# A change to a kernel

A Trainium2 kernel in raw Bass. Each change is traced through the code before it is run; then its result is given, and at the end why.

## The inputs

From the reference program:

~~~python
D_MODEL = 1024
BATCH = 1
SEQ = 512
DEPTH = 2
CHUNK = 64
NORM_EPS = 1e-6
L2_EPS = 1e-6
D_FF = 2816
MACARON_WEIGHT = 0.5
DN_HEADS = 4
DN_HEAD_DIM = 128
DN_WIDTH = DN_HEADS * DN_HEAD_DIM
CONV_K = 4
SWA_Q_HEADS = 8
SWA_KV_HEADS = 2
SWA_GROUP = SWA_Q_HEADS // SWA_KV_HEADS
SWA_HEAD_DIM = 64
SWA_Q_WIDTH = SWA_Q_HEADS * SWA_HEAD_DIM
SWA_KV_WIDTH = SWA_KV_HEADS * SWA_HEAD_DIM
SWA_WINDOW = 128
WINDOW_CHUNKS = SWA_WINDOW // CHUNK
ROPE_THETA = 10000.0
MIX_SPLIT_SIZES = (DN_WIDTH, DN_WIDTH, DN_WIDTH, DN_WIDTH, DN_HEADS, DN_HEADS,
                   SWA_Q_WIDTH, SWA_KV_WIDTH, SWA_KV_WIDTH, D_MODEL, D_MODEL)
MIX_IN_WIDTH = sum(MIX_SPLIT_SIZES)
kernel_name = "hybrid_gdn_swa_macaron_block"
_drawn_inputs = setup_inputs
def setup_inputs(seed: int = 0) -> dict:
    key = jax.random.key(seed)
    ks = jax.random.split(key, 24)
    f32 = jnp.float32
    def dense(k, fan_in, fan_out):
        return jax.random.normal(k, (DEPTH, fan_in, fan_out), f32) * fan_in ** -0.5
    def gain(k, n):
        return 1.0 + 0.02 * jax.random.normal(k, (DEPTH, n), f32)
    dt = jnp.exp(jax.random.uniform(ks[10], (DEPTH, DN_HEADS), f32, math.log(1e-3), math.log(1e-1)))
    return {
        "x": jax.random.normal(ks[0], (BATCH, SEQ, D_MODEL), f32),
        "ffn1_pre_norm": gain(ks[1], D_MODEL),
        "ffn1_w_in": dense(ks[2], D_MODEL, 2 * D_FF),
        "ffn1_w_out": dense(ks[3], D_FF, D_MODEL),
        "ffn1_post_norm": gain(ks[4], D_MODEL),
        "mix_pre_norm": gain(ks[5], D_MODEL),
        "mix_w_in": dense(ks[6], D_MODEL, MIX_IN_WIDTH),
        "dn_conv_w": jax.random.normal(ks[7], (DEPTH, CONV_K, 3 * DN_WIDTH), f32) * CONV_K ** -0.5,
        "dn_a_log": jnp.log(jax.random.uniform(ks[8], (DEPTH, DN_HEADS), f32, 1.0, 16.0)),
        "dn_dt_bias": dt + jnp.log(-jnp.expm1(-dt)),
        "dn_out_norm": gain(ks[9], DN_HEAD_DIM),
        "swa_sinks": jax.random.normal(ks[11], (DEPTH, SWA_Q_HEADS), f32),
        "w_branch_a": dense(ks[12], DN_WIDTH, D_MODEL),
        "w_branch_b": dense(ks[13], SWA_Q_WIDTH, D_MODEL),
        "mix_w_out": dense(ks[14], D_MODEL, D_MODEL),
        "mix_post_norm": gain(ks[15], D_MODEL),
        "ffn2_pre_norm": gain(ks[16], D_MODEL),
        "ffn2_w_in": dense(ks[17], D_MODEL, 2 * D_FF),
        "ffn2_w_out": dense(ks[18], D_FF, D_MODEL),
        "ffn2_post_norm": gain(ks[19], D_MODEL),
    }
def setup_inputs(seed=0):
    import zlib
    import numpy as np
    out = dict(_drawn_inputs(seed))
    spreads = {}
    factors = {'ffn1_post_norm': 2.955,
     'dn_out_norm': 8.839,
     'swa_sinks': 8.0,
     'ffn2_pre_norm': 4.145,
     'ffn2_post_norm': 16.281,
     'mix_post_norm': 3.0}
    for name, (base, spread) in spreads.items():
        noise = np.random.default_rng([zlib.crc32(name.encode()), seed]).standard_normal(out[name].shape)
        drawn = base * np.exp(spread * noise) if base else spread * noise
        out[name] = jnp.asarray(drawn.astype(out[name].dtype))
    for name, factor in factors.items():
        out[name] = (out[name] * factor).astype(out[name].dtype)
    return out
~~~

## The kernel

This version passes the check below. Parts that the changes do not touch are left out, as marked.

~~~python
import concourse.bass as bass
from concourse import mybir
from contextlib import ExitStack
DEPTH, SEQ, D, FF = 2, 512, 1024, 2816
P = 128
KT = D // P
FT = FF // P
TT = SEQ // P
CH = 64
NCH = SEQ // CH
H = 4
EPS = 1e-6
DK_SCALE = float(P) ** -0.5
SWA_SCALE = float(CH) ** -0.5
RING = 4
RAWS = 2
A_CHUNKS = (FT // 2) * (KT // 2)
B_CHUNKS = FT
M_CHUNKS = 56
LAST = 4
LAYER_CHUNKS = 2 * (A_CHUNKS + B_CHUNKS) + M_CHUNKS
CHUNK_A = (0, A_CHUNKS + B_CHUNKS + M_CHUNKS)
CHUNK_M = A_CHUNKS + B_CHUNKS
M_UNITS = 36 * 4 + 4 * 2 + 8 * 4 + 8
LAYER_UNITS = 2 * (4 * A_CHUNKS + B_CHUNKS) + M_UNITS
UNIT_A = (0, 4 * A_CHUNKS + B_CHUNKS + M_UNITS)
UNIT_M = 4 * A_CHUNKS + B_CHUNKS
FFN_TILES, M_TILES = 2 * FT, 16
LAYER_TILES = 2 * FFN_TILES + M_TILES
TILE_A = (0, FFN_TILES + M_TILES)
TILE_M = FFN_TILES
HALVES = range(16, 20)
def ends(L, n):
    return L == DEPTH - 1 and n == 2
def m_unit(j):
    return UNIT_M + (4 * j if j < 16 else 64 + 2 * (j - 16) if j < 20 else 72 + 4 * (j - 20) if j < 48 else 184 + (j - 48))
G_PRE = (0, 16, 8)
C_CONV = 24
C_ONORM = 72
C_ALOG, C_DT, C_SINK = 73, 77, 81
C_BA = 85
NPAR = C_BA + 64
K_ID, K_ONE, K_TRI, K_STRICT, K_ROT = (P * i for i in range(5))
# ... lines 44 to 46 left out
K_LEV = K_I8 + 8
LEVELS = (4, 5)
TOP = LEVELS[-1]
K_UP, K_BLK = K_LEV + 64 * len(LEVELS), K_LEV + 64 * len(LEVELS) + 64
NCONST = K_BLK + 64
SB = 16
# ... lines 53 to 103 left out
MIX_STEPS = mix_steps()
# ... lines 105 to 139 left out
def count_uses():
    seen, use = {b: 0 for b in (2, 3, 4, 5, 6, 7)}, {}
    for j in range(M_CHUNKS):
        for step in MIX_STEPS[j]:
            for b in banks_of(step):
                use[step, b] = seen[b]
                seen[b] += 1
    for h in range(1, 4):
        use[("lst", h), 5] = use[("lst", 0), 5]
    return use, seen
USE, USES = count_uses()
def block_cols(v, lev, odd):
    s = 1 << lev
    names = " ".join("pabcd"[:len(v.shape) - 1])
    w = v.rearrange(f"{names} (n o s) -> {names} n o s", o=2, s=s)
    return w[:, :, odd, :] if len(v.shape) == 2 else w[:, :, :, odd, :]
def half_cols(v, lev):
    return v.rearrange("p (c n s) -> p c n s", c=8, s=1 << lev)
class Signal:
    def __init__(self, handle, per, grant=0):
        self.h, self.per, self.grant = handle, per, grant
    def at(self, layer, n):
        return layer * self.per + (n + self.grant)
def trunk(nc, wstream, xin, par, gpost, consts, rope, out):
    f32, f32r = mybir.dt.float32, mybir.dt.float32r
    ALU, ACT, AX = mybir.AluOpType, mybir.ActivationFunctionType, mybir.AxisListType
    ctx = ExitStack()
    with ctx:
# ... lines 168 to 170 left out
        def at(name, shape, off, dt=f32):
            return nc.alloc_sbuf_tensor_at(name, shape, dt, offset=base + int(off))
        X_AT, HHI_AT, HLO_AT = 0, 16 * kb, 60 * kb
# ... lines 174 to 181 left out
        tmp = at("tmp", [P, 6, SEQ], 184 * kb)
# ... lines 183 to 185 left out
        def small(name, cols, dt=f32):
            off = free[0]
            free[0] += -(-cols // 8) * 32
            return at(name, [P, cols], off, dt)
# ... lines 190 to 193 left out
        ssx, msx, rx = small("ssx", 4), small("msx", 4), small("rx", 4)
        neghalf, half = small("neghalf", 4), small("half", 16)
# ... lines 196 to 211 left out
        Z = at("Z", [P, 16, CH], 48 * kb)
        S = at("S", [P, H, P], 48 * kb)
# ... lines 214 to 222 left out
        NN = at("NN", [P, 16, P], 60 * kb)
# ... lines 224 to 236 left out
        z = at("z", [P, H, SEQ], 144 * kb)
        gates = at("gates", [P, 16, SEQ], 72 * kb)
        yahi = at("yahi", [P, 4, SEQ], 24 * kb, f32r)
        yalo = at("yalo", [P, 4, SEQ], 32 * kb, f32r)
        ybhi = at("ybhi", [P, 4, SEQ], 8 * kb, f32r)
        yblo = at("yblo", [P, 4, SEQ], 40 * kb, f32r)
        m1 = [at("m1a", [P, 4, SEQ], 0), at("m1b", [P, 4, SEQ], 16 * kb)]
        ps = ctx.enter_context(nc.psum_tensor("ps", [P, 8 * SEQ], f32))
        def bank(b, lo=0, n=SEQ, p0=0, p1=P):
            return ps[p0:p1, b * SEQ + lo:b * SEQ + lo + n]
        x_home = nc.dram_tensor("x_home", [P, TT, D], f32).ap()
        dg_home = nc.dram_tensor("dg_home", [8, 16, SB, SB], f32).ap()
        sol_home = nc.dram_tensor("sol_home", [8, 16, SB, SB], f32).ap()
        def sem(name, per, grant=0):
            return Signal(ctx.enter_context(nc.semaphore(name)), per, grant)
        raw_ready = [sem(f"raw_ready{i}", LAYER_CHUNKS // RING * 16) for i in range(RING)]
        hi_done = sem("hi_done", LAYER_CHUNKS)
        split_done = sem("split_done", LAYER_CHUNKS, 4)
        gemm_done = sem("gemm_done", LAYER_UNITS, 16)
        tile_read = sem("tile_read", LAYER_TILES, 8)
        par_in, con_in = sem("par_in", 0), sem("con_in", 0)
        id_in, g_in = sem("id_in", 0), sem("g_in", 48)
        x_in = [sem(f"x_in{i}", 0) for i in range(TT)]
        prepared = sem("prepared", 0)
        y_done = sem("y_done", 9)
        ysq_done = sem("ysq_done", 12)
        msy_done = sem("msy_done", 12)
        ry_done = sem("ry_done", 12)
        yg_done = sem("yg_done", 24)
        x_new = sem("x_new", 24)
        xsq_done = sem("xsq_done", 12, 4)
        msx_done = sem("msx_done", 12, 4)
        rx_done = sem("rx_done", 12, 4)
        xs_done = sem("xs_done", 24, 8)
        turned = sem("turned", 24, 8)
        u_hi = sem("u_hi", 48, 16)
        u_lo = sem("u_lo", 48, 16)
        m_read = sem("m_read", 38)
        ff_tanh = sem("ff_tanh", 2 * FT)
        h_hi = sem("h_hi", 2 * FT)
        h_lo = sem("h_lo", 2 * FT)
        dve_link = sem("dve_link", DVE_LINKS)
        act_link = sem("act_link", ACT_LINKS)
        pool_link = sem("pool_link", POOL_LINKS)
        pe_begun, pool_begun = sem("pe_begun", 0), sem("pool_begun", 0)
        misc = {b: sem(f"misc{b}", USES[b]) for b in USES}
        misc_out = {b: sem(f"misc_out{b}", USES[b], 1) for b in USES}
        x_out = sem("x_out", 16)
        x_back = sem("x_back", 16)
# ... lines 286 to 341 left out
        def chunks(v):
            return v.rearrange("p (n c) -> p n c", c=CH)
        def attn_in(i):
            return sq[:, :, i, :] if i < 4 else chunks(sk[:, :])
        def many(v, n):
            return v.rearrange("p (a c) -> p a c", a=1).to_broadcast([P, n, 64])
        def pc(layer, col, n=1):
            return prm[:, bass.ds(layer * NPAR + col, n)]
        def tile_pair(t):
            return ps[:, t * D:(t + 1) * D]
        def slot_of(t, half):
            return tmp[:, 2 * (t % 2) + half, :]
        def turned_at(h, k, lo=0, n=2 * P):
            return bank(4 * h + 2 * (k // 4) + k % 2, (k % 4) // 2 * 2 * P + lo, n)
        def stage_gain(st, L, k):
            return pc(L, G_PRE[st] + k)
# ... lines 358 to 371 left out
            def load(L, c, s, cols=1024):
                s = (s + 3) % RING
                sp.wait_ge(split_done.h, split_done.at(L, c + 3 - RAWS + 1))
                sp.dma_start(raw[:, s % RAWS, 0:cols], wstream[L * LAYER_CHUNKS + (c + 3)][:, 0:cols]).then_inc(raw_ready[s].h, 16)
            def ffn(L, f):
                with sp.Fori(0, FT // 2) as it:
                    for s in range(4):
                        load(L, it * 4 + (CHUNK_A[f] + s), CHUNK_A[f] + s)
                for i in range(B_CHUNKS - 3 * ends(L, 2 * f)):
                    load(L, CHUNK_A[f] + A_CHUNKS + i, CHUNK_A[f] + A_CHUNKS + i)
# ... lines 382 to 407 left out
        def _(pe):
            pe.sem_inc(gemm_done.h, 16)
            def mm3(o, s, w, bhi, blo, first, last):
                lh, ll = whi[:, s, w * P:(w + 1) * P], wlo[:, s, w * P:(w + 1) * P]
                pe.matmul(o, lh, bhi, start=first, stop=False)
                pe.matmul(o, lh, blo, start=False, stop=False)
                return pe.matmul(o, ll, bhi, start=False, stop=last)
            def turn_tile(L, st, t):
                h, lo = t // 2, t % 2 * P
                for half in range(2):
                    pe.wait_ge(xs_done.h, xs_done.at(L, 8 * (st - 1) + 2 * t + half + 1))
                    if t % 2 == 0 and half == 0 and (L or st):
                        pe.wait_ge(yg_done.h, yg_done.at(L, 8 * (st - 1) + 4 * h + 4))
                    for q in range(4):
                        last = pe.transpose(turned_at(h, 4 * half + q, lo, P), slot_of(t, half)[:, q * P:(q + 1) * P], ident)
                    last.then_inc(turned.h, 1)
# ... lines 424 to 441 left out
            def out_stage(L, n, c, kn, shi, slo, before):
                def part(k, t):
                    s, tok = (c + k) % RING, slice(t * P, (t + 1) * P)
                    for half in range(2):
                        o, w = bank(2 * t + half), slice(half * SEQ, half * SEQ + SEQ)
                        if k == 0:
                            before(0, 2 * t + half)
                        pe.matmul(o, shi[:, k, tok], whi[:, s, w], start=k == 0, stop=False)
                        pe.matmul(o, shi[:, k, tok], wlo[:, s, w], start=False, stop=False)
                        last = pe.matmul(o, slo[:, k, tok], whi[:, s, w], start=False, stop=k == kn - 1)
                    return last
                for k in range(kn - LAST):
                    pe.wait_ge(split_done.h, split_done.at(L, c + k + 1))
                    before(k, None)
                    for t in (2, 3, 0, 1):
                        last = part(k, t)
                    last.then_inc(gemm_done.h, 1)
                end = range(kn - LAST, kn)
                for t in range(2):
                    for k in end:
                        if t == 0:
                            pe.wait_ge(split_done.h, split_done.at(L, c + k + 1))
                            before(k, None)
                        last = part(k, t)
                    last.then_inc(y_done.h, 1)
                part(end[0], 2)
                part(end[0], 3).then_inc(gemm_done.h, 1)
                for k in end[1:]:
                    last = part(k, 2)
                last.then_inc(y_done.h, 1)
                if not ends(L, n):
                    turn_tile(L, n + 1, 0)
                for k in end[1:]:
                    last = part(k, 3)
                    last.then_inc(gemm_done.h, 1)
                    if k == end[1] and not ends(L, n):
                        turn_tile(L, n + 1, 1)
            def chunk(L, c, s, outs, ks, bhi, blo, k0, kn, before=None):
                pe.wait_ge(split_done.h, split_done.at(L, c + 1))
                for m, o in enumerate(outs):
                    if before is not None:
                        before(m)
                    for i, k in enumerate(ks):
                        last = mm3(o, s, i * len(outs) + m, bhi[:, k, :], blo[:, k, :], k == k0, k == kn - 1)
                    last.then_inc(gemm_done.h, 1)
            def ffn(L, f):
                def group_in(it, odd):
                    for s in range(4):
                        def before(m, s=s):
                            if s == 0 and not (isinstance(it, int) and it == 1):
                                pe.wait_ge(tile_read.h, tile_read.at(L, it * 4 + (TILE_A[f] - 8 + m + 1)))
                        chunk(L, it * 4 + (CHUNK_A[f] + s), (CHUNK_A[f] + s) % RING, [bank(4 * odd + m) for m in range(4)],
                              (2 * s, 2 * s + 1), uhi, ulo, 0, KT, before)
                def before_out(k, b):
                    if b is None:
                        pe.wait_ge(h_lo.h, h_lo.at(L, f * FT + k + 1))
                    else:
                        pe.wait_ge(tile_read.h, tile_read.at(L, TILE_A[f] + (36 + b - 4 if b >= 4 else 40 + b) + 1))
                first_group(L, 2 * f, CHUNK_A[f])
                group_in(1, 1)
                group_in(2, 0)
                with pe.Fori(3, FT // 2 - 1, 2) as it:
                    group_in(it, 1)
                    group_in(it + 1, 0)
                out_stage(L, 2 * f, CHUNK_A[f] + A_CHUNKS, FT, hhi, hlo, before_out)
            def use(L, step, b):
                pe.wait_ge(misc_out[b].h, misc_out[b].at(L, USE[step, b]))
            def done(ins, b):
                ins.then_inc(misc[b].h, 1)
            def free_of_waits():
                pe.sem_inc(pe_begun.h, 1)
            def mixer(L):
                def got(step, b):
                    pe.wait_ge(misc_out[b].h, misc_out[b].at(L, USE[step, b] + 1))
                def half(v, a, i):
                    return v[CH * a:CH * a + CH, i, :]
                def do(step):
# ... lines 519 to 693 left out
                    elif k == "sv":
# ... lines 695 to 703 left out
                        for h in range(H):
                            last = pe.matmul(bank(4, h * P, P), Zf[:, 4 * t + h, :], vtm[:, t, h, :], start=True, stop=t == 0)
                            if t:
                                last = pe.matmul(bank(4, h * P, P), wneg[:, h, P * t:P * t + P], S[:, h, :], start=False, stop=True)
                        done(last, 4)
                    elif k == "so":
                        t = step[1]
                        if t:
                            use(L, step, 7)
                            free_of_waits()
                            for h in range(H):
                                last = pe.matmul(bank(7, h * P, P), kq[:, 1, h, P * t:P * t + P], S[:, h, :], start=True, stop=True)
                            done(last, 7)
                        use(L, step, 6)
# ... lines 718 to 720 left out
                        for h in range(H):
                            last = pe.matmul(bank(6, h * P, P), attnT[:, 4 * t + h, :], vn[:, h, :], start=True, stop=True)
                        done(last, 6)
                        if t < TT - 1:
                            use(L, step, 4)
                            for h in range(H):
                                last = pe.matmul(bank(4, h * P, P), ktl[:, t, h, :], vn[:, h, :], start=True, stop=True)
                            done(last, 4)
                    elif k == "otr":
# ... lines 730 to 742 left out
                        def before(m, i=i, g0=g0):
                            if i == 0:
                                prev = (g0 + m - 4 if g0 <= 16 else 14 + m if g0 == 18 and m > 1 else 16 + m if g0 == 18 else g0 + m - 4)
                                pe.wait_ge(m_read.h, m_read.at(L, prev + 1))
                                if g0 == 18 and m > 1:
                                    pe.wait_ge(misc_out[m].h, misc_out[m].at(L, USES[m]))
                        chunk(L, c, c % RING, [bank(m) for m in range(nt)], (2 * i, 2 * i + 1), uhi, ulo, 0, KT, before)
                    elif j >= 40:
                        grp, i = (j - 40) // 2, j % 2
                        y = (ybhi, yblo) if grp < 2 else (yahi, yalo)
                        def before(m, grp=grp, i=i):
                            if i == 0 and grp == 0:
                                pe.wait_ge(m_read.h, m_read.at(L, 34 + m + 1))
                            elif i == 0:
                                pe.wait_ge(tile_read.h, tile_read.at(L, TILE_M + 4 * grp + m - 4 + 1))
                            if m == 0 and grp % 2 == 0:
                                pe.wait_ge(ys_lo.h, ys_lo.at(L, 4 * (grp // 2) + 2 * i + 2))
                        chunk(L, c, c % RING, [bank(m) for m in range(4)], (2 * i, 2 * i + 1), *y, 0, 4, before)
                    for step in MIX_STEPS[j]:
                        do(step)
                def before_out(k, b):
                    if b is None:
                        pe.wait_ge(mg_lo.h, mg_lo.at(L, k + 1))
                    elif b >= 4:
                        pe.wait_ge(misc_out[b].h, misc_out[b].at(L, USES[b]))
                    else:
                        pe.wait_ge(tile_read.h, tile_read.at(L, TILE_M + 12 + b + 1))
                out_stage(L, 1, CHUNK_M + 48, KT, uhi, ulo, before_out)
            pe.wait_ge(id_in.h, 16)
            turn_tile(0, 0, 0)
            turn_tile(0, 0, 1)
            for L in range(DEPTH):
                ffn(L, 0)
                mixer(L)
                ffn(L, 1)
        @block.scalar
        def _(act):
            def split(s, slot_free, cols=1024):
                act.wait_ge(raw_ready[s].h, slot_free[0])
                act.wait_ge(gemm_done.h, slot_free[1])
                act.activation(whi[:, s, 0:cols], raw[:, s % RAWS, 0:cols], ACT.Copy).then_inc(hi_done.h, 1)
            def turn(L, c4):
                return L * (LAYER_CHUNKS // RING * 16) + c4
            linked = [0]
            def link(L, ins):
                linked[0] += 1
                ins.then_inc(act_link.h, 1)
                act.wait_ge(act_link.h, act_link.at(L, linked[0]))
            squares = [0]
            def y_square(L, n, t, unit):
                if t < 3:
                    act.wait_ge(y_done.h, y_done.at(L, 3 * n + t + 1))
                else:
                    act.wait_ge(gemm_done.h, gemm_done.at(L, unit + LAST))
                if t:
                    act.wait_ge(ysq_done.h, ysq_done.at(L, 4 * n + t))
                act.activation(junk[:, 0, :], tile_pair(t), ACT.Square, accum_out=ssy[:, t:t + 1]).then_inc(ysq_done.h, 1)
            def x_square(L, st, t):
                if L or st:
                    act.wait_ge(x_new.h, x_new.at(L, 8 * (st - 1) + 2 * t + 2))
                else:
                    act.wait_ge(x_in[t].h, 16)
                if t:
                    act.wait_ge(xsq_done.h, xsq_done.at(L, 4 * (st - 1) + t))
                act.activation(junk[:, 1, :], x[:, t, :], ACT.Square, accum_out=ssx[:, t:t + 1]).then_inc(xsq_done.h, 1)
            def x_scale(L, st, t):
                act.wait_ge(rx_done.h, rx_done.at(L, 4 * (st - 1) + t + 1))
                if t >= 2:
                    act.wait_ge(turned.h, turned.at(L, 8 * (st - 1) + 2 * (t - 2) + 2))
                for half in range(2):
                    act.activation(slot_of(t, half), x[:, t, half * SEQ:(half + 1) * SEQ], ACT.Copy, scale=rx[:, t:t + 1]) \
                       .then_inc(xs_done.h, 1)
            def u_round(L, st, h):
                for k in range(KT):
                    act.wait_ge(turned.h, turned.at(L, 8 * (st - 1) + 4 * h + 3 + k // 4))
                    if k >= 2:
                        act.wait_ge(u_lo.h, u_lo.at(L, 16 * (st - 1) + 8 * h + k - 1))
                    act.activation(uhi[:, k, 2 * P * h:2 * P * h + 2 * P], turned_at(h, k), ACT.Copy, scale=stage_gain(st, L, k)) \
                       .then_inc(u_hi.h, 1)
            def next_split(L, c, q, unit):
                split((c + q) % RING, (turn(L, 16 * ((c + q) // RING + 1)), gemm_done.at(L, unit + q + 1)))
            def boundary(L, n, c, unit):
                if ends(L, n):
                    for t in range(TT):
                        y_square(L, n, t, unit)
                    return
                L1, st = (L, n + 1) if n < 2 else (L + 1, 0)
                y_square(L, n, 0, unit)
                x_square(L1, st, 0)
                y_square(L, n, 1, unit)
                next_split(L, c, 0, unit)
                x_square(L1, st, 1)
                x_scale(L1, st, 0)
                y_square(L, n, 2, unit)
                x_scale(L1, st, 1)
                u_round(L1, st, 0)
                next_split(L, c, 1, unit)
                y_square(L, n, 3, unit)
                next_split(L, c, 2, unit)
                x_square(L1, st, 2)
                next_split(L, c, 3, unit)
                x_scale(L1, st, 2)
                x_square(L1, st, 3)
                x_scale(L1, st, 3)
                u_round(L1, st, 1)
            def group_out(L, f, it, odd):
                for i in range(2):
                    act.wait_ge(gemm_done.h, gemm_done.at(L, it * 16 + (UNIT_A[f] + 12 + 2 * i + 1)))
                    act.activation(tmp[:, 4 + i, :], bank(4 * odd + 2 * i), ACT.Tanh, scale=0.5).then_inc(ff_tanh.h, 1)
                for i in range(2):
                    act.wait_ge(tile_read.h, tile_read.at(L, it * 4 + (TILE_A[f] + 2 * i + 2)))
                    act.activation(hhi[:, bass.ds(it * 2 + i, 1), :].rearrange("p a s -> p (a s)") if not isinstance(it, int)
                                   else hhi[:, 2 * it + i, :], tmp[:, 2 + i, :], ACT.Copy, scale=0.5).then_inc(h_hi.h, 1)
            def ffn(L, f):
                def slot(it, s):
                    c = CHUNK_A[f] + s + 3
                    split(c % RING, (turn(L, it * 16 + 16 * (c // RING + 1)), gemm_done.at(L, it * 16 + (UNIT_A[f] + 4 * s))))
                def group(it, odd):
                    for s in range(4):
                        slot(it, s)
                    group_out(L, f, it, odd)
                for s in range(1, 4):
                    slot(0, s)
                group_out(L, f, 0, 0)
                group(1, 1)
                group(2, 0)
                with act.Fori(3, FT // 2 - 1, 2) as it:
                    group(it, 1)
                    group(it + 1, 0)
                ub = UNIT_A[f] + 4 * A_CHUNKS
                for i in range(B_CHUNKS - 3):
                    c = CHUNK_A[f] + A_CHUNKS + i + 3
                    split(c % RING, (turn(L, 16 * (c // RING + 1)), gemm_done.at(L, ub + i)))
                    if i == 10 and f == 0:
                        act.activation(bab[:, :].rearrange("p (k c) -> p k c", c=16)[:, :, 0:8], pc(L, C_BA, 64).rearrange("p (k c) -> p k c", c=8),
                                       ACT.Copy).then_inc(ba_hi.h, 1)
                boundary(L, 2 * f, CHUNK_A[f] + A_CHUNKS + B_CHUNKS, ub + B_CHUNKS - LAST)
            def mixer(L):
                def ready(step, b):
                    act.wait_ge(misc[b].h, misc[b].at(L, USE[step, b] + 1))
                def do(step):
# ... lines 884 to 902 left out
                    elif k == "conv":
# ... lines 904 to 906 left out
                        if i >= 2:
                            act.wait_ge(silu_done.h, silu_done.at(L, i - 1))
                        act.activation(tmp[:, 4 + i % 2, :], cv[:, h, 0:SEQ], ACT.Copy, scale=pc(L, C_CONV + 4 * i)).then_inc(tap0.h, 1)
                    elif k == "silu":
                        i = step[1]
                        act.wait_ge(conv_done.h, conv_done.at(L, i + 1))
                        act.activation(tmp[:, i % 2, :], tmp[:, 4 + i % 2, :], ACT.Tanh, scale=0.5).then_inc(c_tanh.h, 1)
                    elif k == "gprep":
                        act.activation(ealog[:, :], pc(L, C_ALOG, 4), ACT.Exp).then_inc(ea_done.h, 1)
# ... lines 916 to 947 left out
                    elif k == "lst":
# ... lines 949 to 952 left out
                        if h >= 2:
                            act.wait_ge(l_stat.h, l_stat.at(L, h - 1))
                        act.activation(tmp[:, 2 + h % 2, :], kq[:, 1, h, :], ACT.Square).then_inc(l_sq.h, 1)
                    elif k == "invp":
                        i, lev, b = step[1], step[2], banks_of(step)[0]
# ... lines 958 to 1017 left out
                    elif k == "so":
                        t = step[1]
                        if t:
                            ready(step, 7)
                            for h in range(H):
                                last = act.activation(tmp[:, 2, h * P:(h + 1) * P], bank(7, h * P, P), ACT.Copy,
                                                      scale=exs[:, 4 * t + h:4 * t + h + 1])
                            last.then_inc(misc_out[7].h, 1)
# ... lines 1026 to 1028 left out
                        for h in range(H):
                            last = act.activation(tmp[:, 3, h * P:(h + 1) * P], o[:, t, h, :], ACT.Square,
                                                  accum_out=sso[:, 4 * t + h:4 * t + h + 1])
                        last.then_inc(sso_done.h, 1)
                    elif k == "zsilu":
                        i = step[1]
                        act.wait_ge(m_read.h, m_read.at(L, 18 + i + 1))
                        if i >= 2:
                            act.wait_ge(z_done.h, z_done.at(L, i - 1))
                        act.activation(tmp[:, i % 2, :], z[:, i, :], ACT.Tanh, scale=0.5).then_inc(z_tanh.h, 1)
                    elif k == "ybs":
                        t = step[1]
# ... lines 1041 to 1045 left out
                        if h == 0:
                            act.wait_ge(misc_out[4].h, misc_out[4].at(L, USE[("otr", TT - 1), 4] + 1))
                        act.activation(yahi[:, h, :].rearrange("p (t c) -> p t c", c=P), o[:, :, h, :], ACT.Copy, scale=0.5).then_inc(ys_hi.h, 1)
                    elif k == "evac" and step[1] >= 46:
                        i = step[1] - 46
                        act.wait_ge(mg_done.h, mg_done.at(L, i + 1))
                        act.activation(uhi[:, i, :], tmp[:, 4 + i % 2, :], ACT.Copy, scale=0.5).then_inc(mg_hi.h, 1)
                for j in range(1, 48):
                    c = CHUNK_M + j + 3
                    split(c % RING, (turn(L, 16 * (c // RING + 1)), gemm_done.at(L, m_unit(j))), 512 if j + 3 in HALVES else 1024)
                    for step in MIX_STEPS[j]:
                        do(step)
                for j in range(48, M_CHUNKS - 3):
                    c = CHUNK_M + j + 3
                    split(c % RING, (turn(L, 16 * (c // RING + 1)), gemm_done.at(L, m_unit(j))))
                boundary(L, 1, CHUNK_M + M_CHUNKS, m_unit(M_CHUNKS - LAST))
            def first_split(q):
                act.wait_ge(raw_ready[q].h, 16)
                if q >= RAWS:
                    act.wait_ge(split_done.h, split_done.at(0, q - RAWS + 1))
                act.activation(whi[:, q, :], raw[:, q % RAWS, :], ACT.Copy).then_inc(hi_done.h, 1)
            act.wait_ge(par_in.h, 16)
            x_square(0, 0, 0)
            x_square(0, 0, 1)
            x_scale(0, 0, 0)
            first_split(0)
            x_scale(0, 0, 1)
            u_round(0, 0, 0)
            first_split(1)
            x_square(0, 0, 2)
            first_split(2)
            x_square(0, 0, 3)
            x_scale(0, 0, 2)
            first_split(3)
            x_scale(0, 0, 3)
            u_round(0, 0, 1)
            for L in range(DEPTH):
                linked[0] = 0
                ffn(L, 0)
                mixer(L)
                ffn(L, 1)
                assert linked[0] == ACT_LINKS, f"ACT_LINKS {linked[0]}"
        @block.vector
        def _(dve):
            dve.sem_inc(split_done.h, 4)
            dve.sem_inc(tile_read.h, 8)
            for b in USES:
                dve.sem_inc(misc_out[b].h, 1)
            linked = [0]
            def link(L, ins):
                linked[0] += 1
                ins.then_inc(dve_link.h, 1)
                dve.wait_ge(dve_link.h, dve_link.at(L, linked[0]))
            def split(L, c, s, cols=1024):
                dve.wait_ge(hi_done.h, hi_done.at(L, c + 1))
                dve.tensor_tensor(wlo[:, s, 0:cols], raw[:, s % RAWS, 0:cols], whi[:, s, 0:cols].bitcast(f32), ALU.subtract) \
                   .then_inc(split_done.h, 1)
            def y_mean(L, n, t):
                w = 1.0 if n == 1 else 4.0
                dve.wait_ge(ysq_done.h, ysq_done.at(L, 4 * n + t + 1))
                dve.tensor_scalar(msy[:, t:t + 1], ssy[:, t:t + 1], w / D, w * EPS, ALU.mult, ALU.add).then_inc(msy_done.h, 1)
            def y_gain(L, n, t):
                if t == 0:
                    dve.wait_ge(g_in.h, g_in.at(L, 16 * (n + 1)))
                if t >= 2 and not ends(L, n):
                    dve.wait_ge(turned.h, turned.at(L, 8 * n + 2 * (t - 2) + 2))
                for half in range(2):
                    if t >= 2 and ends(L, n):
                        dve.wait_ge(x_new.h, x_new.at(L, 8 * n + 2 * (t - 2) + half + 1))
                    dve.tensor_tensor(slot_of(t, half), bank(2 * t + half), gain[:, half * SEQ:(half + 1) * SEQ], ALU.mult).then_inc(yg_done.h, 1)
            def x_add(L, n, t):
                dve.wait_ge(ry_done.h, ry_done.at(L, 4 * n + t + 1))
                if n == 1 and t == 0:
                    dve.wait_ge(x_back.h, x_back.at(L, 16))
                for half in range(2):
                    dve.wait_ge(yg_done.h, yg_done.at(L, 8 * n + 2 * t + half + 1))
                    xt = x[:, t, half * SEQ:(half + 1) * SEQ]
                    dve.scalar_tensor_tensor(xt, slot_of(t, half), ry[:, t:t + 1], xt, ALU.mult, ALU.add).then_inc(x_new.h, 1)
            def x_mean(L, st, t):
                dve.wait_ge(xsq_done.h, xsq_done.at(L, 4 * (st - 1) + t + 1))
                dve.tensor_scalar(msx[:, t:t + 1], ssx[:, t:t + 1], 1.0 / D, EPS, ALU.mult, ALU.add).then_inc(msx_done.h, 1)
            def u_rest(L, st, h):
                for k in range(KT):
                    c = slice(2 * P * h, 2 * P * h + 2 * P)
                    dve.wait_ge(u_hi.h, u_hi.at(L, 16 * (st - 1) + 8 * h + k + 1))
                    dve.scalar_tensor_tensor(ulo[:, k, c], turned_at(h, k), stage_gain(st, L, k), uhi[:, k, c].bitcast(f32), ALU.mult,
                                             ALU.subtract).then_inc(u_lo.h, 1)
            def boundary(L, n, c):
                if ends(L, n):
                    for t in range(TT):
                        y_mean(L, n, t)
                        y_gain(L, n, t)
                        x_add(L, n, t)
                    return
                L1, st = (L, n + 1) if n < 2 else (L + 1, 0)
                y_mean(L, n, 0)
                y_gain(L, n, 0)
                x_add(L, n, 0)
                y_mean(L, n, 1)
                y_gain(L, n, 1)
                x_mean(L1, st, 0)
                x_add(L, n, 1)
                split(L, c, c % RING)
                x_mean(L1, st, 1)
                y_mean(L, n, 2)
                y_gain(L, n, 2)
                u_rest(L1, st, 0)
                split(L, c + 1, (c + 1) % RING)
                x_add(L, n, 2)
                y_mean(L, n, 3)
                split(L, c + 2, (c + 2) % RING)
                x_mean(L1, st, 2)
                y_gain(L, n, 3)
                x_add(L, n, 3)
                split(L, c + 3, (c + 3) % RING)
                x_mean(L1, st, 3)
                u_rest(L1, st, 1)
            def group_out(L, f, it, odd):
                for i in range(2):
                    dve.wait_ge(ff_tanh.h, ff_tanh.at(L, it * 2 + (f * FT + i + 1)))
                    dve.scalar_tensor_tensor(tmp[:, i, :], tmp[:, 4 + i, :], 1.0, bank(4 * odd + 2 * i), ALU.add, ALU.mult).then_inc(tile_read.h, 1)
                    dve.wait_ge(gemm_done.h, gemm_done.at(L, it * 16 + (UNIT_A[f] + 12 + 2 * i + 2)))
                    dve.wait_ge(tile_read.h, tile_read.at(L, it * 4 + (TILE_A[f] + 2 * i + 1)))
                    dve.tensor_tensor(tmp[:, 2 + i, :], tmp[:, i, :], bank(4 * odd + 2 * i + 1), ALU.mult).then_inc(tile_read.h, 1)
                for i in range(2):
                    dve.wait_ge(h_hi.h, h_hi.at(L, it * 2 + (f * FT + i + 1)))
# ... lines 1172 to 1176 left out
            def ffn(L, f):
                def group(it, odd):
                    for s in range(4):
                        split(L, it * 4 + (CHUNK_A[f] + s + 3), (CHUNK_A[f] + s + 3) % RING)
                    group_out(L, f, it, odd)
                for s in range(1, 4):
                    split(L, CHUNK_A[f] + s + 3, (CHUNK_A[f] + s + 3) % RING)
                group_out(L, f, 0, 0)
                group(1, 1)
                group(2, 0)
                with dve.Fori(3, FT // 2 - 1, 2) as it:
                    group(it, 1)
                    group(it + 1, 0)
                for i in range(B_CHUNKS - 3):
                    c = CHUNK_A[f] + A_CHUNKS + i + 3
                    split(L, c, c % RING)
                    if i == 10 and f == 0:
                        dve.wait_ge(ba_hi.h, ba_hi.at(L, 1))
                        both = bab[:, :].rearrange("p (k c) -> p k c", c=16)
                        dve.tensor_tensor(both[:, :, 8:16], pc(L, C_BA, 64).rearrange("p (k c) -> p k c", c=8), both[:, :, 0:8].bitcast(f32),
                                          ALU.subtract).then_inc(ba_lo.h, 1)
                boundary(L, 2 * f, CHUNK_A[f] + A_CHUNKS + B_CHUNKS)
            def mixer(L):
                def ready(step, b):
                    dve.wait_ge(misc[b].h, misc[b].at(L, USE[step, b] + 1))
                def got(step, b):
                    dve.wait_ge(misc_out[b].h, misc_out[b].at(L, USE[step, b] + 1))
                def cols(v, lo, n, w, p0=0, p1=P):
                    return v[p0:p1, lo:lo + n].rearrange("p (a c) -> p a c", c=1).to_broadcast([p1 - p0, n, w])
                def do(step):
                    k = step[0]
                    if k == "ba":
                        ready(step, 5)
                        dve.tensor_copy(tmp[0:16, 2, :], bank(5, 0, SEQ, 0, 16)).then_inc(misc_out[5].h, 1)
                    elif k == "bat":
                        ready(step, 5)
# ... lines 1213 to 1231 left out
                    elif k == "evac" and step[1] >= 38:
# ... lines 1233 to 1242 left out
                        else:
# ... lines 1244 to 1248 left out
                            dve.wait_ge(tile_read.h, tile_read.at(L, TILE_M + 8 + i + 1))
                            dve.tensor_tensor(tmp[:, 4 + i % 2, :], tmp[:, 4 + i % 2, :], m1[i // 4][:, i % 4, :], ALU.add).then_inc(mg_done.h, 1)
                            dve.wait_ge(mg_hi.h, mg_hi.at(L, i + 1))
                            dve.scalar_tensor_tensor(ulo[:, i, :], tmp[:, 4 + i % 2, :], 0.5, uhi[:, i, :].bitcast(f32), ALU.mult,
# ... lines 1253 to 1315 left out
                    elif k == "solve":
                        dve.wait_ge(tri_in.h, tri_in.at(L, 16))
                        dve.wait_ge(sol_init.h, sol_init.at(L, 1))
                        X = sol[:, 0:SB * SB].rearrange("p (i j) -> p i j", j=SB)
# ... lines 1320 to 1353 left out
                    elif k == "rope":
# ... lines 1355 to 1359 left out
                        if i < 4:
                            dve.tensor_tensor(attn_in(i), chunks(tmp[:, 2 + i % 2, :]), chunks(tmp[:, i % 2, :]), ALU.add).then_inc(roped.h, 1)
                        else:
                            dve.tensor_tensor(skz[0:CH, 0, :], tmp[0:CH, 2, :], tmp[0:CH, 0, :], ALU.add)
                            dve.tensor_tensor(skz[CH:P, 1, :], tmp[CH:P, 2, :], tmp[CH:P, 0, :], ALU.add).then_inc(roped.h, 1)
                        dve.wait_ge(roped.h, roped.at(L, i + 1))
                        dve.sem_inc(misc_out[b].h, 1)
# ... lines 1367 to 1388 left out
                    elif k == "so":
# ... lines 1390 to 1406 left out
                        else:
                            got(step, 7)
                            dve.tensor_tensor(o[:, t, :, :], src, tmp[:, 2, :].rearrange("p (h d) -> p h d", d=P), ALU.add) \
                               .then_inc(misc_out[6].h, 1)
                    elif k == "on":
# ... lines 1412 to 1424 left out
                                                 z[:, :, t * P:(t + 1) * P], ALU.mult, ALU.mult).then_inc(misc_out[4].h, 1)
                    elif k == "zsilu":
                        i = step[1]
                        dve.wait_ge(z_tanh.h, z_tanh.at(L, i + 1))
                        dve.scalar_tensor_tensor(z[:, i, :], tmp[:, i % 2, :], 1.0, z[:, i, :], ALU.add, ALU.mult).then_inc(z_done.h, 1)
                    elif k == "ybs":
                        t = step[1]
                        dve.wait_ge(ys_hi.h, ys_hi.at(L, t + 1))
                        dve.tensor_tensor(yblo[:, t, :], yb[:, t, :], ybhi[:, t, :].bitcast(f32), ALU.subtract).then_inc(ys_lo.h, 1)
                    elif k == "yas":
                        h = step[1]
                        dve.wait_ge(ys_hi.h, ys_hi.at(L, 4 + h + 1))
                        dve.scalar_tensor_tensor(yalo[:, h, :].rearrange("p (t c) -> p t c", c=P), o[:, :, h, :], 0.5,
                                                 yahi[:, h, :].rearrange("p (t c) -> p t c", c=P).bitcast(f32), ALU.mult, ALU.subtract) \
                           .then_inc(ys_lo.h, 1)
                for j in range(1, 48):
                    c = CHUNK_M + j + 3
                    split(L, c, c % RING, 512 if j + 3 in HALVES else 1024)
                    for step in MIX_STEPS[j]:
                        do(step)
                for j in range(48, M_CHUNKS - 3):
                    c = CHUNK_M + j + 3
                    split(L, c, c % RING)
                boundary(L, 1, CHUNK_M + M_CHUNKS)
            dve.wait_ge(par_in.h, 16)
            x_mean(0, 0, 0)
            x_mean(0, 0, 1)
            split(0, 0, 0)
            u_rest(0, 0, 0)
            split(0, 1, 1)
            x_mean(0, 0, 2)
            split(0, 2, 2)
            x_mean(0, 0, 3)
            split(0, 3, 3)
            u_rest(0, 0, 1)
            dve.wait_ge(con_in.h, 16)
            for L in range(DEPTH):
                linked[0] = 0
                ffn(L, 0)
                mixer(L)
                ffn(L, 1)
                assert linked[0] == DVE_LINKS, f"DVE_LINKS {linked[0]}"
        @block.gpsimd
        def _(pool):
            pool.memset(neghalf[:, :], -0.5)
            pool.memset(half[:, :], 0.5).then_inc(prepared.h, 1)
            pool.wait_ge(prepared.h, 1)
            linked = [0]
            def y_power(L, n, t):
                pool.wait_ge(msy_done.h, msy_done.at(L, 4 * n + t + 1))
                pool.tensor_tensor(ry[:, t:t + 1], msy[:, t:t + 1], neghalf[:, 0:1], ALU.pow).then_inc(ry_done.h, 1)
            def x_power(L, st, t):
                pool.wait_ge(msx_done.h, msx_done.at(L, 4 * (st - 1) + t + 1))
                pool.tensor_tensor(rx[:, t:t + 1], msx[:, t:t + 1], neghalf[:, 0:1], ALU.pow).then_inc(rx_done.h, 1)
            def boundary(L, n):
                if ends(L, n):
                    for t in range(TT):
                        y_power(L, n, t)
                    return
                L1, st = (L, n + 1) if n < 2 else (L + 1, 0)
                for what, t in ((y_power, 0), (y_power, 1), (x_power, 0), (x_power, 1), (y_power, 2), (y_power, 3), (x_power, 2), (x_power, 3)):
                    if what is y_power:
                        y_power(L, n, t)
                    else:
                        x_power(L1, st, t)
            def load_gain(L, n):
                pool.dma_start(gain[:, :], gpost[3 * L + n]).then_inc(g_in.h, 16)
            def mixer(L):
                def do(step):
# ... lines 1494 to 1550 left out
                    elif k == "rope":
                        i = step[1]
                        if i == 0:
                            pool.wait_ge(rope_in.h, rope_in.at(L, 16))
                            pool.wait_ge(silu_done.h, silu_done.at(L, 12))
                        if i >= 2:
                            pool.wait_ge(roped.h, roped.at(L, i - 1))
                        pool.wait_ge(m_read.h, m_read.at(L, (12 + i if i < 4 else 16) + 1))
                        pool.tensor_tensor(chunks(tmp[:, i % 2, :]), attn_in(i), chunks(rcs[:, 0, :]), ALU.mult).then_inc(rot_cos.h, 1)
                pool.wait_ge(u_lo.h, u_lo.at(L, 16))
                pool.sem_inc(pool_begun.h, 1)
                pool.dma_start(x_home, x[:, :, :]).then_inc(x_out.h, 16)
                pool.dma_start(rcs[:, :, :], rope).then_inc(rope_in.h, 16)
                pool.memset(cv[:, :, 0:3], 0.0).then_inc(pad_zero.h, 1)
                pool.memset(attnT[:, :, 0:CH], 0.0).then_inc(a_zero.h, 1)
                pool.memset(skz[:, :, :], 0.0).then_inc(skz_zero.h, 1)
                for j in range(M_CHUNKS):
                    for step in MIX_STEPS[j]:
                        do(step)
                    if j == 47:
                        pool.wait_ge(mg_done.h, mg_done.at(L, 8))
                        pool.wait_ge(gemm_done.h, gemm_done.at(L, m_unit(44)))
                        pool.wait_ge(x_out.h, x_out.at(L, 16))
                        pool.sem_inc(pool_begun.h, 1)
                        pool.dma_start(x[:, :, :], x_home).then_inc(x_back.h, 16)
                        pool.wait_ge(misc_out[4].h, misc_out[4].at(L, USE[("otr", TT - 1), 4] + 1))
                        load_gain(L, 1)
            load_gain(0, 0)
            for t in range(TT):
                x_power(0, 0, t)
            for L in range(DEPTH):
                boundary(L, 0)
                mixer(L)
                boundary(L, 1)
                pool.wait_ge(yg_done.h, yg_done.at(L, 16))
                load_gain(L, 2)
                boundary(L, 2)
                if L < DEPTH - 1:
                    pool.wait_ge(yg_done.h, yg_done.at(L, 24))
                    load_gain(L + 1, 0)
DVE_LINKS = 100
ACT_LINKS = 2
POOL_LINKS = 3
def constants():
    import numpy as np
    i = np.arange(P)
    c = np.zeros((P, NCONST), np.float32)
    c[:, K_ID:K_ID + P] = np.eye(P)
    c[:, K_ONE:K_ONE + P] = 1.0
    c[:, K_TRI:K_TRI + P] = i[:, None] <= i[None, :]
    c[:, K_STRICT:K_STRICT + P] = i[:, None] > i[None, :]
    half = CH // 2
    for m in range(P):
        d = m % CH
        c[m + half if d < half else m - half, K_ROT + m] = -1.0 if d < half else 1.0
    r, q = (i % CH)[:, None], np.arange(CH)[None, :]
    c[:, K_I64:K_I64 + 64] = r == q
    c[:, K_TRI64:K_TRI64 + 64] = r <= q
    c[:, K_M01:K_M01 + 64] = (i[:, None] < CH) | (r <= q)
    c[:16, K_I8:K_I8 + 8] = (i[:16, None] % 8) == np.arange(8)[None, :]
    c[:, K_UP:K_UP + 64] = (r // SB == q // SB) & (r < q)
    c[:, K_BLK:K_BLK + 64] = r // SB == q // SB
# ... lines 1613 to 1615 left out
    inv = np.float32(10000.0) ** (-np.arange(half, dtype=np.float32) / np.float32(half))
    ang = np.arange(SEQ, dtype=np.float32)[None, :] * inv.astype(np.float32)[:, None]
    rope = np.stack([np.tile(np.cos(ang), (4, 1)), np.tile(np.sin(ang), (4, 1))], 1)
    return c, np.ascontiguousarray(rope.astype(np.float32))
# ... lines 1620 to 1626 left out
        def put(w, k, tiles):
            b = np.stack([w[P * kk:P * kk + P, t] for kk in k for t in tiles], 1)
            ws[c[0], :, :b.shape[1] * P] = b.reshape(P, -1)
            c[0] += 1
        def ffn(w_in, w_out):
            for g in range(FT // 2):
                tiles = [np.arange(o + P * (2 * g + i), o + P * (2 * g + i) + P) for i in range(2) for o in (0, FF)]
                for s in range(4):
                    put(w_in, (2 * s, 2 * s + 1), tiles)
            for k in range(FT):
                put(w_out, (k,), cols(0, 8))
        def cols(o, n):
            return [np.arange(o + P * m, o + P * m + P) for m in range(n)]
# ... lines 1640 to 1673 left out
def kernel(**inputs):
# ... lines 1675 to 1684 left out
    for name, v in (("wstream", ws), ("x", x), ("par", par), ("gp", gp), ("con", con), ("rope", rope)):
        arrays[f"in_{name}_dram"] = v
        args.append(nc.dram_tensor(f"in_{name}_dram", v.shape, _mybir.dt.from_np(v.dtype), kind="ExternalInput").ap())
    args.append(nc.dram_tensor("out_0_dram", (TT, P, D), _mybir.dt.float32, kind="ExternalOutput").ap())
# ... lines 1689 to 1693 left out
~~~

## The check

Each version is built for the chip and then run in the instruction-level simulator with its race detector on. The run must end, and the outputs must be finite and agree with the reference within bounds. A version can fail by a data race, a semaphore race, a deadlock, NaN or inf, wrong values, a read of memory that it has not written, or a refusal by the build. The simulator fills memory that was never written with NaN and refuses most reads of bytes that still belong to an earlier tile.

## Change 1, to the kernel above

~~~diff
--- before.py
+++ after.py
@@ -13,6 +13,7 @@
 DK_SCALE = float(P) ** -0.5
 SWA_SCALE = float(CH) ** -0.5
 RING = 4
+AWAKE = (24, 3, 4)
 RAWS = 2
 A_CHUNKS = (FT // 2) * (KT // 2)
 B_CHUNKS = FT
@@ -258,6 +259,7 @@
         id_in, g_in = sem("id_in", 0), sem("g_in", 48)
         x_in = [sem(f"x_in{i}", 0) for i in range(TT)]
         prepared = sem("prepared", 0)
+        zeros_in = sem("zeros_in", 0)
         y_done = sem("y_done", 9)
         ysq_done = sem("ysq_done", 12)
         msy_done = sem("msy_done", 12)
@@ -768,9 +770,16 @@
                     else:
                         pe.wait_ge(tile_read.h, tile_read.at(L, TILE_M + 12 + b + 1))
                 out_stage(L, 1, CHUNK_M + 48, KT, uhi, ulo, before_out)
+            def keep_awake(n):
+                for _ in range(n):
+                    pe.matmul(bank(7, 0, P), tmp[:, 4, 0:P], tmp[:, 4, P:2 * P], start=True, stop=True)
+            pe.wait_ge(zeros_in.h, 1)
+            keep_awake(AWAKE[0])
             pe.wait_ge(id_in.h, 16)
             turn_tile(0, 0, 0)
+            keep_awake(AWAKE[1])
             turn_tile(0, 0, 1)
+            keep_awake(AWAKE[2])
             for L in range(DEPTH):
                 ffn(L, 0)
                 mixer(L)
@@ -1067,9 +1076,9 @@
             act.wait_ge(par_in.h, 16)
             x_square(0, 0, 0)
             x_square(0, 0, 1)
-            x_scale(0, 0, 0)
+            act.wait_ge(xs_done.h, xs_done.at(0, -8 + 2))
+            x_scale(0, 0, 1)
             first_split(0)
-            x_scale(0, 0, 1)
             u_round(0, 0, 0)
             first_split(1)
             x_square(0, 0, 2)
@@ -1446,9 +1455,15 @@
                     c = CHUNK_M + j + 3
                     split(L, c, c % RING)
                 boundary(L, 1, CHUNK_M + M_CHUNKS)
+            dve.memset(tmp[:, 4, 0:2 * P], 0.0).then_inc(zeros_in.h, 1)
+            def x_scale(t):
+                dve.wait_ge(rx_done.h, rx_done.at(0, t - 4 + 1))
+                for half in range(2):
+                    dve.tensor_scalar(slot_of(t, half), x[:, t, half * SEQ:(half + 1) * SEQ], rx[:, t:t + 1], None, ALU.mult).then_inc(xs_done.h, 1)
             dve.wait_ge(par_in.h, 16)
             x_mean(0, 0, 0)
             x_mean(0, 0, 1)
+            x_scale(0)
             split(0, 0, 0)
             u_rest(0, 0, 0)
             split(0, 1, 1)
@@ -1575,9 +1590,9 @@
                         pool.dma_start(x[:, :, :], x_home).then_inc(x_back.h, 16)
                         pool.wait_ge(misc_out[4].h, misc_out[4].at(L, USE[("otr", TT - 1), 4] + 1))
                         load_gain(L, 1)
-            load_gain(0, 0)
             for t in range(TT):
                 x_power(0, 0, t)
+            load_gain(0, 0)
             for L in range(DEPTH):
                 boundary(L, 0)
                 mixer(L)
~~~

### Trace

1. The hunks in order.
 - `AWAKE = (24, 3, 4)`: a module tuple of matmul counts.
 - `zeros_in = sem("zeros_in", 0)`: one more semaphore, no grant, per-layer 0.
 - PE prologue: `keep_awake` writes bank 7, columns 0 to 127, from `tmp[:, 4, 0:256]`. It runs 24, 3 and 4 times around `turn_tile(0, 0, 0)` and `turn_tile(0, 0, 1)`, after a wait on `zeros_in`.
 - ACT prologue: `x_scale(0, 0, 0)` is removed, a wait on `xs_done` is added, and `x_scale(0, 0, 1)` moves before `first_split(0)`.
 - DVE prologue: a memset of `tmp[:, 4, 0:2 * P]`, a local `x_scale(t)`, and a call `x_scale(0)` after the two `x_mean` calls. It touches `x`, `rx`, `tmp` rows 0 and 1, `rx_done` and `xs_done`.
 - Pool: `load_gain(0, 0)` moves after the four `x_power` calls.

2. The matmul operands. Does `keep_awake` read bytes no one wrote? It reads `tmp[:, 4, 0:P]` and `tmp[:, 4, P:2 * P]`, columns 0 to 255 of row 4. The memset is `dve.memset(tmp[:, 4, 0:2 * P], 0.0).then_inc(zeros_in.h, 1)`: the same 256 columns on all 128 partitions. PE does `pe.wait_ge(zeros_in.h, 1)`, and the memset is the only increment. The increment sits on the writing instruction, so it fires at completion. Both operands are f32 in SBUF, K=128, M=128, N=128, and the output is 512 bytes per partition in one 2 KiB bank. The product is 0, so no NaN arises. Closed by the `zeros_in` wait.

3. Who overwrites `tmp` row 4 later? In the printed startup, ACT and DVE use `slot_of(t, half) = tmp[:, 2 * (t % 2) + half, :]`, rows 0 to 3 only. The first printed writer of row 4 is `act.activation(tmp[:, 4 + i, :], bank(4 * odd + 2 * i), ACT.Tanh, ...)` in `group_out(0, 0, 0, 0)`. It waits for `gemm_done.at(0, 13)`, value 29 with the grant of 16. Those 13 units are increments on PE matmuls issued after all 31 `keep_awake` matmuls. The Trainium skill, on TensorE, states that matmuls start and complete in program order, so the operand reads are over. Aliases of the `tmp` region lie in lines partly left out; the later code already holds row 4 as `tmp`.

4. Bank 7. `bank(7, 0, P)` is `ps` columns 3584 to 3711. Does another engine touch bank 7 in that window? `turned_at(h, k)` uses bank `4*h + 2*(k//4) + k%2`. For h=0 and k=0..7 these are 0,1,0,1,2,3,2,3; for h=1 they are 4,5,4,5,6,7,6,7. So `turn_tile(0, 0, 0)` and `turn_tile(0, 0, 1)` write banks 0 to 3, and ACT's `u_round(0, 0, 0)` and DVE's `u_rest(0, 0, 0)` read banks 0 to 3. They may overlap the last four dummy matmuls, but in other banks, so no bank collision arises. Bank 7 is first read by `u_round(0, 0, 1)` at k=5, which waits `turned.at(0, -8 + 4 + 3 + 1)`, value 8. PE reaches that count only after the transposes of tiles 2 and 3, behind all dummy matmuls. `first_group` is left out, but everything it issues on PE comes later in the same queue.

5. Accumulation bits. Could `start=True` clear the bits of an open group? The dummies clear bank 7 on all four quadrants. No group is open there before `first_group`; the transposes between dummies go to banks 0 to 3. Later printed groups begin with a start flag (`start=k == 0` and `k == k0`), so the zeros are overwritten. Nothing waits on the dummies and they carry no increment, so `gemm_done` keeps its count.

6. DVE `x_scale(0)`. Is tile 0 of `x` present? DVE has no wait on `x_in[0]`. Before it, `x_mean(0, 0, 0)` waits `xsq_done.at(0, -4 + 0 + 1)`, value 1, incremented by ACT's `x_square(0, 0, 0)`, which waited `x_in[0].h` for 16 and read the whole tile. The DMA is therefore ordered before DVE through ACT. For `rx[:, 0:1]`: `rx_done.at(0, 0 - 4 + 1)` is -3+4=1, and Pool's `x_power(0, 0, 0)` is the first increment. Pool cannot pass it by, since its increments go 1, 2, 3, 4 in t order.

7. Legality of `dve.tensor_scalar(slot, x, rx[:, t:t + 1], None, ALU.mult)`. The scalar is a [P,1] f32 SBUF operand, a pointer scalar allowed on the Vector engine per the Trainium skill's vector page. All operands start at partition 0, so the different-quadrant hang does not apply. The second scalar `None` with no second operator is a plain one-operation form; nothing printed objects. The result is x times rx, the same value as ACT's Copy with a scale.

8. `xs_done` now has two incrementers. Can a wait be met by the wrong one? DVE contributes counts 1 and 2 in its strict FIFO. ACT executes `act.wait_ge(xs_done.h, xs_done.at(0, -8 + 2))`, value -6+8=2, before its own `x_scale(0, 0, 1)`, which gives counts 3 and 4. PE waits 1 and 2 for tile 0, 3 and 4 for tile 1. Counts 1 and 2 can come only from DVE, because ACT is gated at 2. Tiles 2 and 3 give 5 to 8 from ACT as before. The prologue total remains 8, matching the grant in `sem("xs_done", 24, 8)`. No semaphore race.

9. Reuse of slots 0 and 1. `x_scale(0, 0, 2)` on ACT writes rows 0 and 1, now after a DVE write. It waits `turned.at(0, -8 + 2)`, value 2: PE has finished the transposes of tile 0, which waited for DVE's counts 1 and 2. Both overwrite and read are ordered. For `rx` column 0, Pool's next write waits the fifth `msx_done`, incremented by a later DVE instruction than the read.

10. Could the new order lock up? ACT: square 0, square 1, wait `xs_done` 2, scale 1, first split 0. DVE: mean 0, mean 1, scale 0, split 0. DVE's scale 0 needs Pool's power 0, which needs mean 0. ACT's wait needs DVE's scale 0, which precedes `split(0, 0, 0)`. ACT's scale 1 needs `rx_done` 2, from mean 1, which DVE issued before scale 0. DVE's split 0 waits `hi_done` 1 from `first_split(0)`, which ACT reaches next. PE's `zeros_in` wait depends on a memset before DVE's first wait. `u_round(0, 0, 0)` needs `turned` 3, from tile 1, after three unconditioned dummies. No cycle.

11. The moved `load_gain(0, 0)`. It is now issued once Pool passes `msx_done` 4, which DVE gives after `x_mean(0, 0, 3)`; none of those needs `g_in`. The first consumer, `y_gain(0, 0, 0)`, waits `g_in.at(0, 16)`, and the first boundary comes after the whole FFN. The next gain DMA, at j == 47 of the mixer, comes after that consumer's chain. The later issue removes no ordering.

12. Weighing. No fault was found. The riskiest new access is DVE's share of `xs_done` together with its write of `tmp` rows 0 and 1. It is closed by `act.wait_ge(xs_done.h, xs_done.at(0, -8 + 2))` for the counts and by the `turned` wait in `x_scale(0, 0, 2)` for the bytes. The residue is hidden layout and `first_group`. The forecast is a pass.

Verdict before the run: it passes the check (chance of passing: 90 in 100).

### Result

The version passed the check. It also gave the right result on a Trainium2 chip.

## Why change 1 passed

A near version failed with a semaphore race:

~~~text
SemaphoreRace: DVE (I-13520) increments semaphore 116:prepared from 1 to 2 and is not ordered after Pool (I-16463)'s wait for it >= 1, which can be met by Pool (I-16461) (incremented it to 1) and also by this update: on hardware the wait may pass after either.
~~~

From that version to this one:

~~~diff
--- before.py
+++ after.py
@@ -260,4 +260,5 @@
         x_in = [sem(f"x_in{i}", 0) for i in range(TT)]
         prepared = sem("prepared", 0)
+        zeros_in = sem("zeros_in", 0)
         y_done = sem("y_done", 9)
         ysq_done = sem("ysq_done", 12)
@@ -773,5 +774,5 @@
                 for _ in range(n):
                     pe.matmul(bank(7, 0, P), tmp[:, 4, 0:P], tmp[:, 4, P:2 * P], start=True, stop=True)
-            pe.wait_ge(prepared.h, 2)
+            pe.wait_ge(zeros_in.h, 1)
             keep_awake(AWAKE[0])
             pe.wait_ge(id_in.h, 16)
@@ -1455,5 +1456,5 @@
                     split(L, c, c % RING)
                 boundary(L, 1, CHUNK_M + M_CHUNKS)
-            dve.memset(tmp[:, 4, 0:2 * P], 0.0).then_inc(prepared.h, 1)
+            dve.memset(tmp[:, 4, 0:2 * P], 0.0).then_inc(zeros_in.h, 1)
             def x_scale(t):
                 dve.wait_ge(rx_done.h, rx_done.at(0, t - 4 + 1))
~~~

The easiest place to break was the new start signal for the dummy matmuls. They read `tmp[:, 4, 0:2 * P]`, which the DVE memset fills, so PE needs a count that cannot be reached without that memset, and no wait that does not count the memset's increment may be met by it. `zeros_in` gives it: one increment on the memset, one wait, `pe.wait_ge(zeros_in.h, 1)`.

The near version put the memset's increment on `prepared`. Pool already does `pool.memset(half[:, :], 0.5).then_inc(prepared.h, 1)` and then `pool.wait_ge(prepared.h, 1)`. With DVE also incrementing, Pool's wait for 1 could be met by either update. The message names exactly this: DVE (I-13520) raises `prepared` from 1 to 2, unordered after Pool's wait (I-16463), which Pool's I-16461 could also meet. On hardware Pool might then use `neghalf` before its own memset finished. The deciding rule comes from the message: a wait must not be satisfiable by an increment that it does not count and that is ordered neither after the wait nor after the increments it counts.

`xs_done` also has two incrementing engines now, but there `act.wait_ge(xs_done.h, xs_done.at(0, -8 + 2))` places ACT's increments after DVE's two, and those two have no rival below count 2. The given chip result was correct for this version; no chip result is shown for the near version.

The trace in hindsight. The forecast was right. Steps 2 and 8 decide it: step 2 finds "the memset is the only increment" of `zeros_in`, which the printed code bears out, and step 8 counts DVE's 1 and 2, then ACT's 3 and 4, then 5 to 8 for tiles 2 and 3, matching the grant of 8. The last step ranked `xs_done` as riskiest; the near run shows the start signal was as delicate. Steps 3 and 5 rest partly on left-out lines (aliases of `tmp`, `first_group`), and step 7 on the builder taking `None`; the pass settles that operand form and shows no conflict in this build.

To carry over. When an instruction on a second engine increments a semaphore, list every wait on it and check that each threshold can be met only by the intended increments; either a separate semaphore or a wait that orders one engine's increments after the other's provides that here.
